# A change to a kernel

A Trainium2 kernel in Tile. Each change is traced through the code before it is run; then its result is given, and at the end why.

## The inputs

From the reference program:

~~~python
D_MODEL = 1024
BATCH = 1
SEQ = 256
DEPTH = 2
CTX_LEN = 256
GRID_W = 64
N_HEADS = 16
HEAD_DIM = D_MODEL // N_HEADS
D_FF = 2816
N_MIXERS = 2
NA_KH_MAX = 8
NA_KW = 16
NA_QC = 16
NA_KBW = 2 * NA_KW
CONV_W = 3
ROPE_BASE = 10000.0
N_MOD = 9
N_NA_LAYERS = (DEPTH + N_MIXERS - 1) // N_MIXERS
N_CONV_LAYERS = DEPTH // N_MIXERS
DN_ALPHA = (2.0 * DEPTH) ** 0.25
DN_BETA = (8.0 * DEPTH) ** -0.25
LN_EPS = 1e-6
kernel_name = "hybrid_natten_shortconv_deepnorm_dit"
_drawn_inputs = setup_inputs
def setup_inputs(seed: int = 0) -> dict:
    key = jax.random.key(seed)
    ks = jax.random.split(key, 16)
    D, F = D_MODEL, D_FF
    def nrm(k, shape, s):
        return jax.random.normal(k, shape, jnp.float32) * s
    return {
        "x": nrm(ks[0], (BATCH, SEQ, D), 1.0),
        "c": nrm(ks[1], (BATCH, D), 1.0),
        "ctx": nrm(ks[2], (BATCH, CTX_LEN, D), 1.0),
        "c_ctx": nrm(ks[3], (D,), 1.0),
        "ada_w": nrm(ks[4], (DEPTH, D, N_MOD * D), 0.5 * D ** -0.5),
        "ada_b": nrm(ks[5], (DEPTH, N_MOD * D), 0.02),
        "ln_g": 1.0 + nrm(ks[6], (DEPTH, 3, D), 0.02),
        "ln_b": nrm(ks[7], (DEPTH, 3, D), 0.02),
        "ffn_w_in": nrm(ks[8], (DEPTH, 2, D, 2 * F), D ** -0.5),
        "ffn_w_out": nrm(ks[9], (DEPTH, 2, F, D), DN_BETA * F ** -0.5),
        "na_w_qkv": nrm(ks[10], (N_NA_LAYERS, D, 3 * D), D ** -0.5),
        "na_w_out": nrm(ks[11], (N_NA_LAYERS, D, D), DN_BETA * D ** -0.5),
        "na_rpb": nrm(ks[12], (N_NA_LAYERS, N_HEADS, 2 * NA_KH_MAX - 1, 2 * NA_KW - 1), 0.1),
        "sc_w_in": nrm(ks[13], (N_CONV_LAYERS, D, 3 * D), D ** -0.5),
        "sc_conv": nrm(ks[14], (N_CONV_LAYERS, CONV_W, D), CONV_W ** -0.5),
        "sc_w_out": nrm(ks[15], (N_CONV_LAYERS, D, D), DN_BETA * D ** -0.5),
    }
def setup_inputs(seed=0):
    import zlib
    import numpy as np
    out = dict(_drawn_inputs(seed))
    spreads = {}
    factors = {'ctx': 200.0, 'ada_b': 4.438, 'na_rpb': 64.0, 'c_ctx': 8.0}
    for name, (base, spread) in spreads.items():
        noise = np.random.default_rng([zlib.crc32(name.encode()), seed]).standard_normal(out[name].shape)
        drawn = base * np.exp(spread * noise) if base else spread * noise
        out[name] = jnp.asarray(drawn.astype(out[name].dtype))
    for name, factor in factors.items():
        out[name] = (out[name] * factor).astype(out[name].dtype)
    return out
~~~

## The kernel

This version passes the check below.

~~~python
from contextlib import ExitStack
from itertools import islice
import concourse.bass as bass
import concourse.tile as tile
from concourse import mybir
from concourse.masks import make_identity
from concourse._compat import with_exitstack
F32 = mybir.dt.float32
F32R = mybir.dt.float32r
AF = mybir.ActivationFunctionType
ALU = mybir.AluOpType
AX = mybir.AxisListType
PSUM = bass.MemoryType.PSUM
P = 128
D = 1024
FF = 2816
KC = D // P
NH = 16
HD = 64
ALPHA = float((2.0 * 2) ** 0.25)
EPS = 1e-6
NP = FF // 256
UK = 2
KU = KC // UK
UN = UK * 512
NACT = 38
S2 = 7
WB = (4, 6, 6)
PB = {"mm": 3, "at": 3, "tp": 2}
W_EARLY = 60
ADA_LATE = 100
LN_EARLY = 60
LEAD = 6
XAT = 1
LN_LAG = 5
G_LAG = 3
@with_exitstack
def backbone_kernel(
    ctx: ExitStack,
    tc: tile.TileContext,
    x, c, ctxt, c_ctx, ada_w, ada_b, ln_g, ln_b,
    ffn_w_in, ffn_w_out, na_w_qkv, na_w_out, na_rpb_rev,
    sc_w_in, sc_conv, sc_w_out, rope_tab, win_mask, out,
):
    nc = tc.nc
    sync = nc.sync
    cp = ctx.enter_context(tc.tile_pool(name="cp", bufs=1))
    wp = ctx.enter_context(tc.tile_pool(name="wp", bufs=3))
    ap = ctx.enter_context(tc.tile_pool(name="ap", bufs=NACT))
    sp = ctx.enter_context(tc.tile_pool(name="sp", bufs=2))
    pp = ctx.enter_context(tc.tile_pool(name="pp", bufs=4, space=PSUM))
    ctx.enter_context(tc.manual_schedule(engines={mybir.EngineType.PE}))
    phase = tc.tile_pool(name="ph0", bufs=1)
    hp = phase.__enter__()
    uid = [0]
    w_early = [0]
    ext = [0, 0]
    ada_late = [0]
    def nm(s):
        uid[0] += 1
        return f"{s}_{uid[0]}"
    def act(dt=F32, s="a"):
        return ap.tile([P, 512], dt, tag="act", name=nm(s))
    def bank(tag, s):
        return pp.tile([P, 512], F32, tag=tag, bufs=PB[tag], name=nm(s))
    def mmb(s="mm", t=0):
        return bank("at" if t % 2 else "mm", s)
    def tpb(s="tp"):
        return bank("tp", s)
    def split(src, hi, lo):
        nc.scalar.activation(hi, src, AF.Copy)
        nc.vector.tensor_tensor(out=lo, in0=src, in1=hi.bitcast(F32), op=ALU.subtract)
    clock = [0]
    waiting = []
    background = [None, 0.0, 0.0]
    class Late:
        def __init__(self, n, fn):
            self.due, self.fn, self.val, self.done = clock[0] + n, fn, None, False
            waiting.append(self)
        def get(self):
            if not self.done:
                self.done = True
                waiting.remove(self)
                self.val = self.fn()
            return self.val
    def settle():
        while waiting:
            waiting[0].get()
    def bg_step():
        with tc.high_priority(offset=-ada_late[0]):
            if next(background[0], 0) == 0:
                background[0] = None
    def tick(n=1):
        clock[0] += n
        for w in [w for w in waiting if w.due <= clock[0]]:
            w.get()
        background[2] += background[1] * n
        while background[0] is not None and background[2] >= 1:
            background[2] -= 1
            bg_step()
    def set_background(gen, rate):
        background[:] = [gen, rate, 0.0]
    def drain():
        while background[0] is not None:
            bg_step()
    def mmu(ps, ops, first, last):
        n = len(ops)
        for i, (lh, ll, rh, rl) in enumerate(ops):
            nc.tensor.matmul(ps, lh, rh, start=first and i == 0, stop=False)
            nc.tensor.matmul(ps, lh, rl, start=False, stop=False)
        for i, (lh, ll, rh, rl) in enumerate(ops):
            nc.tensor.matmul(ps, ll, rh, start=False, stop=last and i == n - 1)
    def wunit(srcs, kn, s):
        raw = wp.tile([P, UN], F32, tag="wr", bufs=WB[0], name=nm(s + "r"))
        ext[1] += 1
        if ext[0] and ext[1] % 4 == 0:
            hi = hp.tile([P, UN], F32R, tag="whx", bufs=2, name=nm(s + "h"))
            lo = hp.tile([P, UN], F32R, tag="wlx", bufs=2, name=nm(s + "l"))
        else:
            hi = wp.tile([P, UN], F32R, tag="wh", bufs=WB[1], name=nm(s + "h"))
            lo = wp.tile([P, UN], F32R, tag="wl", bufs=WB[2], name=nm(s + "l"))
        rv, hv, lv = (t[:, :kn * 512].rearrange("p (a b) -> p a b", a=kn) for t in (raw, hi, lo))
        with tc.high_priority(offset=w_early[0]):
            for src, c in srcs:
                sync.dma_start(rv[:, :, c:c + src.shape[2]], src)
            split(raw[:, :kn * 512], hi[:, :kn * 512], lo[:, :kn * 512])
        return hv, lv
    def wrows(w, r0, n, c0, s):
        src = w[r0:r0 + n * P, c0:c0 + 512].rearrange("(k p) n -> p k n", p=P)
        return wunit([(src, 0)], n, s)
    def wpair(w, u, c0, c1, s):
        if c1 == c0 + 256:
            return wrows(w, u * UK * P, UK, c0, s)
        src = w[u * UK * P:(u + 1) * UK * P, :].rearrange("(k p) n -> p k n", p=P)
        return wunit([(src[:, :, c0:c0 + 256], 0), (src[:, :, c1:c1 + 256], 256)], UK, s)
    ident = cp.tile([P, P], F32, tag="ident", name="ident")
    make_identity(nc, ident)
    lnc = cp.tile([P, 2], F32, tag="lnc", name="lnc")
    nc.gpsimd.memset(lnc[:, 0:1], EPS)
    nc.gpsimd.memset(lnc[:, 1:2], -0.5)
    cst = cp.tile([P, KC, 32], F32, tag="cst", name="cst")
    nc.vector.memset(cst, 0.0)
    warm = cp.tile([1, 1], F32, tag="warm", name="warm")
    nc.gpsimd.memset(warm, 0.0)
    nc.scalar.activation(warm, warm, AF.Silu)
    crow = cp.tile([16, P], F32, tag="crow", name="crow")
    sync.dma_start(crow[0:8], c[0].rearrange("(a b) -> a b", b=P))
    sync.dma_start(crow[8:16], c_ctx.rearrange("(a b) -> a b", b=P))
    pt = tpb("ctp")
    nc.tensor.transpose(pt[:, 0:16], crow, ident[0:16, 0:16])
    nc.scalar.activation(cst[:, :, 0:2], pt[:, 0:16].rearrange("p (v k) -> p k v", v=2), AF.Silu)
    ones = cp.tile([P, 32], F32, tag="ones", name="ones")
    nc.vector.memset(ones, 1.0)
    sel = cp.tile([P, 4], F32, tag="sel", name="sel")
    idv = ident.rearrange("p (o m e) -> p o m e", o=2, m=2)
    nc.vector.tensor_tensor(out=sel.rearrange("p (m v) -> p m v", m=2), in0=idv[:, 0, :, 0:2],
                            in1=idv[:, 1, :, 0:2], op=ALU.add)
    win_sb = cp.tile([P, 64], F32, tag="wmask", name="wmask")
    rope = cp.tile([P, 2, 4, HD], F32, tag="rope", name="rope")
    scr = [tc.dram_tile([2, 9 * D], F32, name=f"scr{i}") for i in range(2)]
    bscr = tc.dram_tile([NH, 64, 7, 64], F32, name="bscr")
    def ada(vecs):
        acc = {}
        for l, m in dict.fromkeys((l, m) for l, m, _ in vecs):
            for k in range(KC):
                w = hp.tile([P, D], F32, tag="ar", bufs=3, name=nm("ar"))
                sync.dma_start(w, ada_w[l, k * P:(k + 1) * P, m * D:(m + 1) * D])
                for i, vec in enumerate(vecs):
                    if vec[:2] != (l, m):
                        continue
                    if k == 0:
                        acc[i] = [hp.tile([P, 512], F32, tag="acc", bufs=4, name=nm("acc")) for _ in range(2)]
                    sc = cst[:, k, vec[2]:vec[2] + 1]
                    for h in range(2):
                        src, a = w[:, h * 512:(h + 1) * 512], acc[i][h]
                        if k == 0:
                            nc.vector.tensor_scalar(a, src, sc, None, op0=ALU.mult)
                        else:
                            nc.vector.scalar_tensor_tensor(out=a, in0=src, scalar=sc, in1=a,
                                                           op0=ALU.mult, op1=ALU.add)
                yield 1
        n = 2 * len(vecs)
        bt = hp.tile([P, 512], F32, tag="adab", name=nm("adab"))
        for i, (l, m, v) in enumerate(vecs):
            sync.dma_start(bt[64 * i:64 * i + 64],
                           bass.AP(ada_b.tensor, ada_b.offset + (l * 9 + m) * D, [[512, 2], [0, 32], [1, 512]]))
        yield 1
        yield 1
        yield 1
        rows = hp.tile([P, 512], F32, tag="adar", name=nm("adar"))
        ps = tpb("ada")
        for i in range(len(vecs)):
            for h in range(2):
                j = 2 * i + h
                nc.tensor.matmul(ps[32 * j:32 * j + 32, :], ones, acc[i][h], start=True, stop=True)
        nc.vector.tensor_tensor(out=rows[:32 * n], in0=ps[:32 * n], in1=bt[:32 * n], op=ALU.add)
        for i, (l, m, v) in enumerate(vecs):
            sync.dma_start(scr[l][v, m * D:(m + 1) * D].rearrange("(a b) -> a b", b=512),
                           rows[64 * i:64 * i + 64:32, :])
        yield 1
    def stream(*groups):
        for g in groups:
            yield from ada(g)
    def row_bc(src, half, s):
        t = act(F32, s)
        sync.dma_start(t, bass.AP(src.tensor, src.offset + half * 512, [[0, P], [1, 512]]))
        return t
    def mod_rows(l, m, s):
        return [row_bc(scr[l][0, m * D:(m + 1) * D], h, s) for h in range(2)]
    def ln_rows(l, i):
        return ([row_bc(ln_g[l, i], h, "lng") for h in range(2)],
                [row_bc(ln_b[l, i], h, "lnb") for h in range(2)])
    def fold_cols(l, v, m, ln):
        r = sp.tile([32, P], F32, tag="mrow", bufs=2, name=nm("mrow"))
        for i, src in enumerate((scr[l][v, (m + 1) * D:(m + 2) * D], scr[l][v, m * D:(m + 1) * D],
                                 ln_g[ln[0], ln[1]], ln_b[ln[0], ln[1]])):
            sync.dma_start(r[8 * i:8 * i + 8], src.rearrange("(a b) -> a b", b=P))
        def rest():
            ps = tpb("mcT")
            nc.tensor.transpose(ps[:, 0:32], r, ident[0:32, 0:32])
            c = sp.tile([P, 6, KC], F32, tag="gcol", bufs=2, name=nm("gcol"))
            nc.vector.tensor_copy(c[:, 0:4].rearrange("p a b -> p (a b)"), ps[:, 0:32])
            nc.vector.scalar_tensor_tensor(out=c[:, 4], in0=c[:, 0], scalar=1.0, in1=c[:, 2], op0=ALU.add, op1=ALU.mult)
            nc.vector.scalar_tensor_tensor(out=c[:, 5], in0=c[:, 0], scalar=1.0, in1=c[:, 3], op0=ALU.add, op1=ALU.mult)
            nc.vector.tensor_tensor(out=c[:, 5], in0=c[:, 5], in1=c[:, 1], op=ALU.add)
            return c[:, 4], c[:, 5]
        return Late(6, rest)
    def residual(ps, xt, gate, wgt, alpha, stats=None):
        t = sp.tile([P, 512], F32, tag="tmp", bufs=3, name=nm("res"))
        nc.vector.scalar_tensor_tensor(out=t, in0=ps, scalar=wgt, in1=gate, op0=ALU.mult, op1=ALU.mult)
        if alpha is None:
            nc.vector.tensor_tensor(out=xt, in0=xt, in1=t, op=ALU.add)
        else:
            nc.vector.scalar_tensor_tensor(out=xt, in0=xt, scalar=alpha, in1=t, op0=ALU.mult, op1=ALU.add)
        if stats is not None:
            nc.vector.bn_stats(stats, xt)
    def stat_tile():
        return sp.tile([P, 2, 6], F32, tag="stats", bufs=6, name=nm("st"))
    def finish_stats(st):
        mv = sp.tile([P, 2], F32, tag="mv", bufs=6, name=nm("mv"))
        nc.vector.bn_aggr(mv, st)
        rs = sp.tile([P, 1], F32, tag="rs", bufs=6, name=nm("rs"))
        nc.gpsimd.tensor_tensor(out=rs, in0=mv[:, 1:2], in1=lnc[:, 0:1], op=ALU.add)
        nc.gpsimd.tensor_tensor(out=rs, in0=rs, in1=lnc[:, 1:2], op=ALU.pow)
        return mv, rs
    def modulated(z, mv, rs, GB, lag):
        for h in range(2):
            nc.vector.tensor_scalar(z[h], z[h], mv[:, 0:1], rs, op0=ALU.subtract, op1=ALU.mult)
        def rest():
            G, B = GB.get()
            res = []
            for h in range(2):
                ps = tpb("hT")
                for k in range(4):
                    nc.tensor.transpose(ps[:, k * P:(k + 1) * P], z[h][:, k * P:(k + 1) * P], ident)
                t = sp.tile([P, 512], F32, tag="s2", bufs=S2, name=nm("h"))
                with tc.high_priority(offset=LN_EARLY):
                    for k in range(4):
                        nc.scalar.activation(t[:, k * P:(k + 1) * P], ps[:, k * P:(k + 1) * P], AF.Identity,
                                             bias=B[:, 4 * h + k:4 * h + k + 1], scale=G[:, 4 * h + k:4 * h + k + 1])
                    hi, lo = act(F32R, "hTh"), act(F32R, "hTl")
                    split(t, hi, lo)
                res.append((hi, lo))
            return res
        return Late(lag, rest)
    def hsl(hT, k):
        hi, lo = hT.get()[k // 4]
        s = (k % 4) * P
        return hi[:, s:s + P], lo[:, s:s + P]
    def lead_in(np):
        r = range(KU)
        o = [(0, 0, u) for u in r] + [(0, 1, u) for u in r[:2]] + [(1, 0, u) for u in r] + [(1, 1, u) for u in r[:2]]
        o += [(t, 1, u) for u in r[2:] for t in range(2)]
        return o + [(t, p, u) for p in range(2, np) for u in r for t in range(2)]
    def panels(cols, w, hTs, order, done, s):
        units, banks = {}, {}
        for t, p, u in order:
            if (p, u) not in units:
                units[p, u] = wpair(w, u, *cols[p], s)
            if (t, p) not in banks:
                banks[t, p] = mmb(s, t)
            hi, lo = units[p, u]
            ops = [(*hsl(hTs[t], UK * u + i), hi[:, i], lo[:, i]) for i in range(UK)]
            mmu(banks[t, p], ops, u == 0, u == KU - 1)
            if u == KU - 1:
                done(p, t, banks.pop((t, p)))
            yield
            tick()
    def run(gen):
        for _ in gen:
            pass
    def gated(func, finish, s):
        part, res = {}, []
        def done(p, t, bk):
            g = sp.tile([P, 256], F32, tag="s2", bufs=S2, name=nm("sil"))
            nc.scalar.activation(g, bk[:, 0:256], func)
            nc.vector.tensor_tensor(out=g, in0=g, in1=bk[:, 256:512], op=ALU.mult)
            part[p, t] = g
            if t == 1:
                def rest():
                    ps = tpb(s)
                    for i in range(2):
                        g = part.pop((p, i))
                        for j in range(2):
                            nc.tensor.transpose(ps[:, j * 256 + i * P:j * 256 + (i + 1) * P], g[:, j * P:(j + 1) * P], ident)
                    return finish(p, ps)
                res.append(Late(G_LAG, rest))
        return done, res
    def order_skew(nu):
        u = [(n, i) for n in range(2) for i in range(nu)]
        o = []
        for i in range(len(u) + LEAD):
            if i < len(u):
                o.append((0, *u[i]))
            if i >= LEAD:
                o.append((1, *u[i - LEAD]))
        return o
    def order_late(nu):
        e = nu - 1
        banks = ((0, 0), (0, 1), (1, 0))
        o = [(t, n, u) for t, n in banks for u in range(e - 1)]
        o += [(t, n, u) for u in (e - 1, e) for t, n in banks]
        return o + [(1, 1, u) for u in range(nu)]
    def out_gemm(w, lhs, nk, order, evac, s, wrow0=0):
        nu = -(-nk // UK)
        units, banks = {}, {}
        for t, n, u in order:
            k0, kn = u * UK, min(UK, nk - u * UK)
            if (n, u) not in units:
                units[n, u] = wrows(w, wrow0 + k0 * P, kn, n * 512, s)
            if (t, n) not in banks:
                banks[t, n] = mmb(s, t)
            hi, lo = units[n, u]
            mmu(banks[t, n], [(*lhs(k0 + i, t), hi[:, i], lo[:, i]) for i in range(kn)], u == 0, u == nu - 1)
            if u == nu - 1:
                with tc.high_priority(offset=LN_EARLY):
                    evac(t, n, banks[t, n])
            yield
            tick()
    w_in, w_out = ffn_w_in[0, 0], ffn_w_out[0, 0]
    ab0 = [hp.tile([P, 512], F32, tag="acc", bufs=4, name=nm("ab0")) for _ in range(2)]
    for h in range(2):
        nc.vector.memset(ab0[h], 0.0)
        sync.dma_start(ab0[h][0:64], bass.AP(ada_b.tensor, ada_b.offset + h * 512, [[D, 2], [0, 32], [1, 512]]))
    xt = []
    for t in range(4):
        if t < 2:
            xt.append([act(F32, "x") for _ in range(2)])
        else:
            big = hp.tile([P, 2, 512], F32, tag="pt", bufs=4, name=nm("xc"))
            xt.append([big[:, 0], big[:, 1]])
    mcol = cp.tile([P, KC, 2, 2], F32, tag="mcol", name="mcol")
    hT0 = []
    def start_quarter(q):
        ps = tpb("ada")
        for k2 in range(KC // 2):
            w = hp.tile([P, D], F32, tag="ar", bufs=3, name=nm("ar")).rearrange("p (k m c) -> p k m c", k=2, m=2)
            for i in range(2):
                k = 2 * k2 + i
                sync.dma_start(w[:, i], bass.AP(ada_w.tensor, ada_w.offset + k * P * 9 * D + q * 256,
                                                [[9 * D, P], [D, 2], [1, 256]]))
            for j in range(4):
                i, m = j // 2, j % 2
                nc.tensor.matmul(ps[32 * j:32 * j + 32, 0:256], cst[:, 2 * k2 + i, :], w[:, i, m, :],
                                 start=(k2 == 0), stop=(k2 == KC // 2 - 1))
            if k2 % 2:
                yield
            if k2 == XAT:
                for t in range(4):
                    src = x[0] if t < 2 else ctxt[0]
                    sync.dma_start(xt[t][q // 2][:, (q % 2) * 256:(q % 2 + 1) * 256],
                                   src[(t % 2) * P:(t % 2 + 1) * P, q * 256:(q + 1) * 256])
        rows = sp.tile([P, 256], F32, tag="s2", bufs=S2, name=nm("rows"))
        nc.vector.tensor_tensor(out=rows, in0=ps[:, 0:256], in1=ab0[q // 2][:, (q % 2) * 256:(q % 2 + 1) * 256], op=ALU.add)
        def xT(k):
            px = tpb("xT")
            for t in range(4):
                nc.tensor.transpose(px[:, t * P:(t + 1) * P], xt[t][k // 4][:, (k % 4) * P:(k % 4 + 1) * P], ident)
            return px
        def mod(k, px):
            t = sp.tile([P, 512], F32, tag="s2", bufs=S2, name=nm("h"))
            for v in range(2):
                nc.vector.tensor_scalar(t[:, v * 256:(v + 1) * 256], px[:, v * 256:(v + 1) * 256],
                                        mcol[:, k, 1, v:v + 1], mcol[:, k, 0, v:v + 1], op0=ALU.mult, op1=ALU.add)
            hi, lo = act(F32R, "h0h"), act(F32R, "h0l")
            split(t, hi, lo)
            hT0.append((hi, lo))
        px = xT(2 * q)
        yield
        pc = tpb("mc")
        for i in range(2):
            nc.tensor.matmul(pc[:, 4 * i:4 * i + 4], rows[:, i * P:(i + 1) * P], sel, start=True, stop=True)
        pv = pc[:, 0:8].rearrange("p (k m v) -> p k m v", k=2, m=2)
        nc.vector.tensor_copy(mcol[:, 2 * q:2 * q + 2, 0, :], pv[:, :, 0, :])
        nc.vector.tensor_scalar(mcol[:, 2 * q:2 * q + 2, 1, :], pv[:, :, 1, :], 1.0, None, op0=ALU.add)
        mod(2 * q, px)
        yield
        mod(2 * q + 1, xT(2 * q + 1))
        yield
    def f0_mm(ps, units, j, z, ks):
        s = slice(z * 256 + j * P, z * 256 + (j + 1) * P)
        for k in ks:
            hi, lo = units[k // UK]
            lh, ll = hi[:, k % UK, s], lo[:, k % UK, s]
            nc.tensor.matmul(ps, lh, hT0[k][0], start=(k == 0), stop=False)
            nc.tensor.matmul(ps, lh, hT0[k][1], start=False, stop=False)
            nc.tensor.matmul(ps, ll, hT0[k][0], start=False, stop=(k == KC - 1))
    def f0_gate(bk):
        t = sp.tile([P, 512], F32, tag="s2", bufs=S2, name=nm("sil0"))
        nc.scalar.activation(t, bk[0], AF.Silu)
        nc.vector.tensor_tensor(out=t, in0=t, in1=bk[1], op=ALU.mult)
        hi, lo = act(F32R, "gh"), act(F32R, "gl")
        split(t, hi, lo)
        return hi, lo
    def w1(p, us=range(KU)):
        return [wpair(w_in, u, p * 256, FF + p * 256, "w1") for u in us]
    def bias_scratch():
        wm = win_sb.unsqueeze(1).to_broadcast([P, 7, 64])
        for h2 in range(NH // 2):
            raw = sp.tile([P, 7, 64], F32, tag="s2", bufs=S2, name=nm("braw"))
            for i in range(2):
                sync.dma_start(raw[64 * i:64 * i + 64],
                               bass.AP(na_rpb_rev.tensor, na_rpb_rev.offset + (2 * h2 + i) * 465 + 4 * 31 - 48,
                                       [[1, 64], [31, 7], [1, 64]]))
            bt = sp.tile([P, 7, 64], F32, tag="s2", bufs=S2, name=nm("bprep"))
            nc.vector.tensor_tensor(out=bt, in0=raw[:, :, ::-1], in1=wm, op=ALU.add)
            sync.dma_start(bscr[2 * h2:2 * h2 + 2].rearrange("h c a b -> (h c) a b"), bt)
    u0, u1 = [], []
    b0 = [[mmb("f0", z) for z in range(2)] for _ in range(2)]
    b1 = [mmb("f0", z) for z in range(2)]
    run(start_quarter(0))
    for q in range(4):
        nxt = start_quarter(q + 1) if q < 3 else iter(())
        u0 += w1(0, [q])
        u1 += w1(1, [q])
        ks = (2 * q, 2 * q + 1)
        for bk, un, j, z in [(b0[j][z], u0, j, z) for j in range(2) for z in range(2)] + [(b1[z], u1, 0, z) for z in range(2)]:
            f0_mm(bk, un, j, z, ks)
            next(nxt, 0)
        run(nxt)
    sync.dma_start(win_sb, win_mask)
    sync.dma_start(rope, rope_tab.rearrange("(t p) a b -> p t a b", p=P))
    w_early[0] = W_EARLY
    set_background(stream([(0, 2, 0), (0, 2, 1)], [(0, 3, 0), (0, 3, 1)], [(0, 4, 0), (0, 4, 1)],
                          [(0, 5, 0), (0, 6, 0)], [(0, 7, 0), (0, 8, 0)], [(1, 0, 0)]), 0.45)
    ada_late[0] = 0
    stats, gates, hTs = {}, [], {}
    GB = None
    parts = ((0, 4), (4, 8), (8, NP))
    for fh, (p0, p1) in enumerate(parts):
        gT = []
        for p in range(p0, p1):
            units = u0 if p == 0 else u1 if p == 1 else w1(p)
            for j in range(2):
                if p == 0:
                    bk = b0[j]
                elif p == 1 and j == 0:
                    bk = b1
                else:
                    bk = []
                    for z in range(2):
                        bk.append(mmb("f0", z))
                        for k in range(0, KC, 2):
                            f0_mm(bk[z], units, j, z, (k, k + 1))
                            tick()
                gT.append(f0_gate(bk))
        if fh == 0:
            bias_scratch()
            for v in range(2):
                big = hp.tile([P, 2, 512], F32, tag="pt", bufs=4, name=nm("gate"))
                sync.dma_start(big.rearrange("p a b -> p (a b)"),
                               bass.AP(scr[0].tensor, scr[0][v, 2 * D:3 * D].offset, [[0, P], [1, D]]))
                gates.append([big[:, 0], big[:, 1]])
            background[1] = 0.4
            ada_late[0] = ADA_LATE
        def evac(t, n, bank, fh=fh):
            if fh < 2:
                residual(bank, xt[t][n], gates[t // 2][n], 0.5, None if fh else ALPHA)
                return
            if n == 0:
                stats[t] = stat_tile()
            residual(bank, xt[t][n], gates[t // 2][n], 0.5, None, stats[t][:, n])
            if n == 1:
                mv, rs = finish_stats(stats[t])
                hTs[t] = modulated(xt[t], mv, rs, GB[t // 2], LN_LAG + (1 if t else 0))
        if fh == 2:
            drain()
            GB = [fold_cols(0, v, 3, (0, 0)) for v in range(2)]
        nk = 2 * (p1 - p0)
        order = [(t, n, u) for n in range(2) for t in range(4) for u in range(nk // UK)]
        run(out_gemm(w_out, lambda k, t: (gT[k][0][:, t * P:(t + 1) * P], gT[k][1][:, t * P:(t + 1) * P]),
                     nk, order, evac, "w2", wrow0=p0 * 256))
    def new_x(l, i):
        lnr = ln_rows(l, i)
        for t in range(2):
            for h in range(2):
                nc.vector.tensor_tensor(out=xt[t][h], in0=xt[t][h], in1=lnr[0][h], op=ALU.mult)
                nc.vector.tensor_tensor(out=xt[t][h], in0=xt[t][h], in1=lnr[1][h], op=ALU.add)
    def sub_end(w, lhs, nk, l, i, gm, wgt, nxt, s, order):
        gate = mod_rows(l, gm, "gate")
        lnr = None if nxt else ln_rows(l, i)
        GB = fold_cols(nxt[0], 0, nxt[1], (l, i)) if nxt else None
        st, hTs = {}, [None, None]
        def evac(t, n, bank):
            if n == 0:
                st[t] = stat_tile()
            residual(bank, xt[t][n], gate[n], wgt, ALPHA, st[t][:, n])
            if n == 1:
                mv, rs = finish_stats(st[t])
                if nxt:
                    hTs[t] = modulated(xt[t], mv, rs, GB, LN_LAG + t)
                else:
                    for h in range(2):
                        nc.vector.scalar_tensor_tensor(out=xt[t][h], in0=xt[t][h], scalar=mv[:, 0:1], in1=lnr[0][h],
                                                       op0=ALU.subtract, op1=ALU.mult)
                    for h in range(2):
                        nc.vector.scalar_tensor_tensor(out=xt[t][h], in0=xt[t][h], scalar=rs, in1=lnr[1][h],
                                                       op0=ALU.mult, op1=ALU.add)
                        sync.dma_start(out[0, t * P:(t + 1) * P, h * 512:(h + 1) * 512], xt[t][h])
        return out_gemm(w, lhs, nk, order, evac, s), hTs, (lambda: new_x(l, i))
    def lhs_T(tl):
        def f(k, t):
            s = (k % 2) * 256 + t * P
            g = tl[k // 2]
            hi, lo = g.get() if isinstance(g, Late) else g
            return hi[:, s:s + P], lo[:, s:s + P]
        return f
    def ffn(hTs, later, l, j, i, gm, nxt):
        def finish(p, ps):
            hi, lo = act(F32R, "gh"), act(F32R, "gl")
            split(ps, hi, lo)
            return hi, lo
        done, gT = gated(AF.Silu, finish, "gT")
        def done2(p, t, bk):
            done(p, t, bk)
            if p == 1 and t == 1:
                later()
        run(panels([(p * 256, FF + p * 256) for p in range(NP)], ffn_w_in[l, j], hTs, lead_in(NP), done2, "w1"))
        drain()
        g, hTs, later = sub_end(ffn_w_out[l, j], lhs_T(gT), 2 * NP, l, i, gm, 0.5, nxt, "w2", order_skew(NP))
        run(g)
        return hTs, later
    def roped(src, t, which, nh):
        n = nh * HD
        C = rope[:, t, 2 * which, :]
        S = rope[:, t, 2 * which + 1, :].rearrange("p (a b e) -> p a b e", a=2, b=2)
        r1 = sp.tile([P, n], F32, tag="s2", bufs=S2, name=nm("r1"))
        r2 = sp.tile([P, n], F32, tag="tmp", bufs=3, name=nm("r2"))
        nc.vector.tensor_tensor(out=r1.rearrange("p (h d) -> p h d", h=nh), in0=src.rearrange("p (h d) -> p h d", h=nh),
                                in1=C.unsqueeze(1).to_broadcast([P, nh, HD]), op=ALU.mult)
        bv = src.rearrange("p (h a b e) -> p h a b e", h=nh, a=2, b=2)
        rv = r2.rearrange("p (h a b e) -> p h a b e", h=nh, a=2, b=2)
        for b in range(2):
            nc.vector.tensor_tensor(out=rv[:, :, :, b, :], in0=bv[:, :, :, 1 - b, :],
                                    in1=S[:, :, b, :].unsqueeze(1).to_broadcast([P, nh, 2, 16]), op=ALU.mult)
        nc.vector.tensor_tensor(out=r1, in0=r1, in1=r2, op=ALU.add)
        return r1
    def bias_tile(h, qt):
        bt = hp.tile([P, 256], F32, tag="bias", bufs=6, name=nm("bias"))
        for i in range(2):
            r = 2 * qt + i
            bias_dma[:] = [sync.dma_start(bt[64 * i:64 * i + 64], bscr[h, :, 3 - r:7 - r, :].rearrange("c a b -> c (a b)"))]
        return bt
    w_qkv = na_w_qkv[0]
    def tile_panel(c0, c1, hl, s, each):
        units = []
        for t, hT in enumerate(hl):
            bk = mmb(s)
            for u in range(KU):
                if t == 0:
                    units.append(wpair(w_qkv, u, c0, c1, s))
                hi, lo = units[u]
                mmu(bk, [(*hsl(hT, UK * u + i), hi[:, i], lo[:, i]) for i in range(UK)], u == 0, u == KU - 1)
                if u == KU - 1:
                    each(t, bk)
                yield
                tick()
    def kv_quarter(g, res):
        krs, v = [], []
        vt = [(act(F32R, "vh"), act(F32R, "vl")) for _ in range(2)]
        def each(t, bk):
            if t < 2:
                krs.append(roped(bk[:, 0:256], t, 1, 4))
            else:
                r1 = sp.tile([P, 256], F32, tag="s2", bufs=S2, name=nm("kc"))
                nc.scalar.activation(r1, bk[:, 0:256], AF.Copy)
                krs.append(r1)
            s = slice((t % 2) * 256, (t % 2) * 256 + 256)
            vh, vl = vt[t // 2]
            split(bk[:, 256:512], vh[:, s], vl[:, s])
            v.append((vh[:, s], vl[:, s]))
        yield from tile_panel(D + g * 256, 2 * D + g * 256, [hTs[t] for t in range(4)], "wkv", each)
        def rest():
            kT = []
            for j in range(2):
                ps = tpb("kT")
                for t in range(4):
                    nc.tensor.transpose(ps[:, t * P:(t + 1) * P], krs[t][:, j * P:(j + 1) * P], ident)
                hi, lo = act(F32R, "kTh"), act(F32R, "kTl")
                split(ps, hi, lo)
                kT.append((hi, lo))
            return kT
        res.append((Late(1, rest), v))
    def q_half(g, res):
        qrs = []
        yield from tile_panel(g * 512, g * 512 + 256, [hTs[0], hTs[1]], "wq", lambda t, bk: qrs.append(roped(bk, t, 0, 8)))
        def rest():
            qT = []
            for j in range(2):
                ps = tpb("qT")
                for i in range(2):
                    for t in range(2):
                        nc.tensor.transpose(ps[:, i * 256 + t * P:i * 256 + (t + 1) * P],
                                            qrs[t][:, (2 * j + i) * P:(2 * j + i + 1) * P], ident)
                hi, lo = act(F32R, "qTh"), act(F32R, "qTl")
                split(ps, hi, lo)
                qT.append((hi, lo))
            return qT
        res.append(Late(2, rest))
    oT = []
    bias_dma = []
    KV, Q = [], []
    def scores(h, qt):
        bt = bias_tile(h, qt)
        S = bank("at", "S")
        hq = h % 8
        p0 = 64 * (h % 2)
        ch = hq // 2
        qh, ql = Q[h // 8].get()[ch // 2]
        qs = slice((ch % 2) * 256 + qt * P, (ch % 2) * 256 + (qt + 1) * P)
        kh, kl = KV[h // 4][0].get()[(h % 4) // 2]
        ps = slice(p0, p0 + 64)
        mmu(S, [(qh[ps, qs], ql[ps, qs], kh[ps, :], kl[ps, :])], True, True)
        nc.vector.tensor_tensor(out=S[:, 0:256], in0=S[:, 0:256], in1=bt, op=ALU.add)
        mx = hp.tile([P, 3], F32, tag="mx", bufs=6, name=nm("mx"))
        nc.vector.tensor_reduce(out=mx[:, 0:1], in_=S, axis=AX.X, op=ALU.max, negate=True)
        pr = hp.tile([P, 512], F32, tag="pr", bufs=3, name=nm("pr"))
        nc.scalar.activation(pr, S, AF.Exp, bias=mx[:, 0:1], accum_out=mx[:, 1:2])
        nc.vector.reciprocal(mx[:, 2:3], mx[:, 1:2])
        nc.scalar.activation(pr, pr, AF.Copy, scale=mx[:, 2:3])
        return pr
    PT = {}
    def probs_T(h, qt, pr):
        if qt == 0:
            PT[h] = [hp.tile([P, 4, 256], F32R, tag="pt", bufs=4, name=nm("pT")) for _ in range(2)]
        pth, ptl = PT[h]
        pt = tpb("PT")
        for k in range(4):
            nc.tensor.transpose(pt[:, k * P:(k + 1) * P], pr[:, k * P:(k + 1) * P], ident)
        split(pt.rearrange("p (k q) -> p k q", k=4), pth[:, :, qt * P:(qt + 1) * P], ptl[:, :, qt * P:(qt + 1) * P])
    def values(h):
        pth, ptl = PT.pop(h)
        p0, hl = 64 * (h % 2), h % 4
        v = KV[h // 4][1]
        o = mmb("o")
        mmu(o[0:64, 0:256], [(*(z[:, hl * 64:(hl + 1) * 64] for z in v[k]), pth[:, k], ptl[:, k]) for k in range(4)], True, True)
        gch = h // 2
        if len(oT) <= gch // 2:
            pool = (lambda s: hp.tile([P, 512], F32R, tag="oT", bufs=6, name=nm(s))) if len(oT) < 3 else (lambda s: act(F32R, s))
            oT.append((pool("oTh"), pool("oTl")))
        oh, ol = oT[gch // 2]
        cs = slice((gch % 2) * 256, (gch % 2) * 256 + 256)
        nc.scalar.activation(oh[p0:p0 + 64, cs], o[0:64, 0:256], AF.Copy)
        nc.vector.tensor_tensor(out=ol[p0:p0 + 64, cs], in0=o[0:64, 0:256], in1=oh[p0:p0 + 64, cs].bitcast(F32),
                                op=ALU.subtract)
    phase.__exit__(None, None, None)
    phase = tc.tile_pool(name="ph1", bufs=1)
    hp = phase.__enter__()
    run(kv_quarter(0, KV))
    run(q_half(0, Q))
    new_x(0, 0)
    def filler():
        yield from kv_quarter(1, KV)
        yield from q_half(1, Q)
        yield from kv_quarter(2, KV)
        yield from kv_quarter(3, KV)
    def last_filler():
        with tc.issue_after(bias_dma[-1].ins):
            gen, nh, lt = sub_end(na_w_out[0], lhs_T(oT), KC, 0, 1, 5, 1.0, (0, 6), "wo", order_late(KU))
        box.extend([nh, lt])
        yield from gen
    box = []
    fill = filler()
    rate = [2.8] * 6 + [3.2] * 8 + [2.2] * 8 + [9.9] * 2 + [1.0] * 12
    credit = 0.0
    steps = [(h, qt) for h in range(NH) for qt in range(2)]
    prs = {}
    LAG = 2
    fin = None
    def fill_some(n):
        for _ in range(n):
            if next(fill, 0) == 0:
                break
    for i in range(len(steps) + LAG + 1):
        if i < len(steps):
            prs[i] = scores(*steps[i])
        credit += rate[min(i, len(rate) - 1)]
        n = int(credit)
        credit -= n
        if i >= 24 and fin is None:
            run(fill)
            fin = last_filler()
            fill = islice(fin, 9)
        fill_some((n + 1) // 2)
        if 0 <= i - LAG < len(steps):
            probs_T(*steps[i - LAG], prs.pop(i - LAG))
        fill_some(n // 2)
        j = i - LAG - 1
        if j >= 0 and steps[j][1] == 1:
            values(steps[j][0])
    run(fill)
    run(fin)
    phase.__exit__(None, None, None)
    hTs, later = box
    phase = tc.tile_pool(name="ph2", bufs=1)
    hp = phase.__enter__()
    ext[0] = 1
    set_background(stream([(1, 1, 0), (1, 2, 0)], [(1, 3, 0)]), 0.35)
    hTs, later = ffn(hTs, later, 0, 1, 2, 8, (1, 0))
    set_background(stream([(1, 4, 0), (1, 5, 0)], [(1, 6, 0)]), 0.35)
    hTs, later = ffn(hTs, later, 1, 0, 0, 2, (1, 3))
    set_background(stream([(1, 7, 0)]), 0.4)
    srow = cp.tile([24, P], F32, tag="srow", name="srow")
    sync.dma_start(srow, sc_conv[0].rearrange("j (k p) -> (j k) p", p=P))
    taps = cp.tile([P, 3, KC], F32, tag="taps", name="taps")
    def taps_rest():
        ps = tpb("scT")
        nc.tensor.transpose(ps[:, 0:24], srow, ident[0:24, 0:24])
        nc.vector.tensor_copy(taps.rearrange("p j k -> p (j k)"), ps[:, 0:24])
    taps_late = Late(8, taps_rest)
    w = sc_w_in[0]
    bT = [None] * 4
    bs = {}
    def conv(n, ps):
        taps_late.get()
        y = sp.tile([P, 512], F32, tag="s2", bufs=S2, name=nm("y"))
        for j in range(2):
            k = 2 * n + j
            u = ps[:, j * 256:(j + 1) * 256]
            yj = y[:, j * 256:(j + 1) * 256]
            nc.vector.tensor_scalar(yj, u, taps[:, 1, k:k + 1], None, op0=ALU.mult)
            nc.vector.scalar_tensor_tensor(out=yj[:, 1:256], in0=u[:, 0:255], scalar=taps[:, 0, k:k + 1],
                                           in1=yj[:, 1:256], op0=ALU.mult, op1=ALU.add)
            nc.vector.scalar_tensor_tensor(out=yj[:, 0:255], in0=u[:, 1:256], scalar=taps[:, 2, k:k + 1],
                                           in1=yj[:, 0:255], op0=ALU.mult, op1=ALU.add)
        nc.vector.tensor_tensor(out=y, in0=y, in1=bT[n].get(), op=ALU.mult)
        hi, lo = act(F32R, "yh"), act(F32R, "yl")
        split(y, hi, lo)
        return hi, lo
    cdone, yT = gated(AF.Copy, lambda p, ps: conv(p - 2, ps), "uT")
    def done(p, t, bk):
        if p >= 2:
            return cdone(p, t, bk)
        b = sp.tile([P, 512], F32, tag="s2", bufs=S2, name=nm("bs"))
        nc.scalar.activation(b, bk, AF.Copy)
        bs[p, t] = b
        if t == 1:
            for j in range(2):
                def rest(j=j):
                    ps = tpb("bT")
                    for i in range(2):
                        for t in range(2):
                            nc.tensor.transpose(ps[:, i * 256 + t * P:i * 256 + (t + 1) * P],
                                                bs[p, t][:, (2 * j + i) * P:(2 * j + i + 1) * P], ident)
                    b = act(F32, "bT")
                    nc.scalar.activation(b, ps, AF.Copy)
                    return b
                bT[2 * p + j] = Late(G_LAG, rest)
            if p == 1:
                later()
    cols = [(0, 256), (512, 768)] + [(D + n * 256, 2 * D + n * 256) for n in range(4)]
    run(panels(cols, w, hTs, lead_in(6), done, "wc"))
    drain()
    set_background(stream([(1, 8, 0)]), 0.35)
    g, hTs, later = sub_end(sc_w_out[0], lhs_T(yT), KC, 1, 1, 5, 1.0, (1, 6), "wo", order_late(KU))
    run(g)
    ffn(hTs, later, 1, 1, 2, 8, None)
    settle()
    phase.__exit__(None, None, None)
_INS = ["x", "c", "ctx", "c_ctx", "ada_w", "ada_b", "ln_g", "ln_b", "ffn_w_in", "ffn_w_out",
        "na_w_qkv", "na_w_out", "na_rpb", "sc_w_in", "sc_conv", "sc_w_out"]
def _shape_constants():
    import numpy as np
    t = np.arange(256)
    inv = 10000.0 ** (-np.arange(16) / 16)
    ar = (t // 64)[:, None] * inv[None]
    ac = (t % 64)[:, None] * inv[None]
    cos = np.stack([np.cos(ar), np.cos(ac)], 1).astype(np.float32)
    sin = np.stack([np.sin(ar), np.sin(ac)], 1).astype(np.float32)
    C = np.stack([cos, cos], 2).reshape(256, 64)
    S = np.stack([-sin, sin], 2).reshape(256, 64)
    q = np.float32(0.125)
    rope = np.stack([C * q, S * q, C, S], 1).astype(np.float32)
    qc = np.arange(64)
    w0 = np.clip(qc - 8, 0, 48)
    ok = (qc[None] >= w0[:, None]) & (qc[None] < w0[:, None] + 16)
    m = np.where(ok, 0.0, -1e30).astype(np.float32)
    return rope, np.concatenate([m, m], 0)
def kernel(**inputs):
    import numpy as np
    import concourse.bacc as bacc
    from concourse.bass_utils import run_bass_kernel_spmd
    nc = bacc.Bacc("TRN2", target_bir_lowering=False, num_devices=1)
    arrays, args = {}, []
    def add(name, a):
        a = np.ascontiguousarray(a)
        arrays[f"in_{name}_dram"] = a
        args.append(nc.dram_tensor(f"in_{name}_dram", a.shape, mybir.dt.from_np(a.dtype), kind="ExternalInput").ap())
    for name in _INS:
        a = np.asarray(inputs[name])
        if name == "na_rpb":
            a = a[0, :, :, ::-1]
        add(name, a)
    rope, mask = _shape_constants()
    add("rope", rope)
    add("mask", mask)
    args.append(nc.dram_tensor("out_0_dram", (1, 256, D), F32, kind="ExternalOutput").ap())
    with tile.TileContext(nc) as tc:
        backbone_kernel(tc, *args)
    r = run_bass_kernel_spmd(nc, [arrays], core_ids=[0])
    return r.results[0]["out_0_dram"]
~~~

## The check

Each version is built for the chip and then run in the instruction-level simulator with its race detector on. The run must end, and the outputs must be finite and agree with the reference within bounds. A version can fail by a data race, a semaphore race, a deadlock, NaN or inf, wrong values, a read of memory that it has not written, or a refusal by the build. The simulator fills memory that was never written with NaN and refuses most reads of bytes that still belong to an earlier tile. Tile gives a tile its slot at its first write; tiles of one tag take their slots in the order in which the code first writes them, while other ready work may be reordered; a deadlock over slots is found when the kernel is built. The race detector takes semaphore waits and drains, with what follows from them, as order. Queue order serves between TensorE's matmuls and transposes, except in the row-tile case below; on another engine it does not order a compute instruction's write after an earlier compute instruction's read, whatever the distance. It also counts as data races, when nothing orders them, two engines on one PSUM bank and 32-partition quadrant, reads included; two matmuls from different row tiles of one tiling mode into one bank and quadrant; and two Pool instructions in which different Q7 cores both read or both write the same 16 partitions, the cores being counted from each operand's start partition. A wait on an engine's compute instruction covers its earlier compute instructions. Most reads of SBUF or PSUM bytes last written under another tensor's name are refused, padding included.

## Change 1, to the kernel above

~~~diff
--- before.py
+++ after.py
@@ -32,6 +32,10 @@
 LN_EARLY = 60
 LEAD = 6
 XAT = 1
+A_LAG = 3
+A_PRE = 4
+NX_AT = 6
+R0, R1, R2, R3 = 2.8, 3.2, 2.2, 1.0
 LN_LAG = 5
 G_LAG = 3
 @with_exitstack
@@ -556,7 +560,7 @@
         nc.vector.tensor_tensor(out=r1, in0=r1, in1=r2, op=ALU.add)
         return r1
     def bias_tile(h, qt):
-        bt = hp.tile([P, 256], F32, tag="bias", bufs=6, name=nm("bias"))
+        bt = hp.tile([P, 256], F32, tag="bias", bufs=4, name=nm("bias"))
         for i in range(2):
             r = 2 * qt + i
             bias_dma[:] = [sync.dma_start(bt[64 * i:64 * i + 64], bscr[h, :, 3 - r:7 - r, :].rearrange("c a b -> c (a b)"))]
@@ -634,7 +638,7 @@
         nc.vector.tensor_tensor(out=S[:, 0:256], in0=S[:, 0:256], in1=bt, op=ALU.add)
         mx = hp.tile([P, 3], F32, tag="mx", bufs=6, name=nm("mx"))
         nc.vector.tensor_reduce(out=mx[:, 0:1], in_=S, axis=AX.X, op=ALU.max, negate=True)
-        pr = hp.tile([P, 512], F32, tag="pr", bufs=3, name=nm("pr"))
+        pr = hp.tile([P, 512], F32, tag="pr", bufs=4, name=nm("pr"))
         nc.scalar.activation(pr, S, AF.Exp, bias=mx[:, 0:1], accum_out=mx[:, 1:2])
         nc.vector.reciprocal(mx[:, 2:3], mx[:, 1:2])
         nc.scalar.activation(pr, pr, AF.Copy, scale=mx[:, 2:3])
@@ -666,9 +670,8 @@
     phase.__exit__(None, None, None)
     phase = tc.tile_pool(name="ph1", bufs=1)
     hp = phase.__enter__()
+    run(q_half(0, Q))
     run(kv_quarter(0, KV))
-    run(q_half(0, Q))
-    new_x(0, 0)
     def filler():
         yield from kv_quarter(1, KV)
         yield from q_half(1, Q)
@@ -681,17 +684,20 @@
         yield from gen
     box = []
     fill = filler()
-    rate = [2.8] * 6 + [3.2] * 8 + [2.2] * 8 + [9.9] * 2 + [1.0] * 12
+    rate = [R0] * 6 + [R1] * 8 + [R2] * 8 + [9.9] * 2 + [R3] * 12
     credit = 0.0
     steps = [(h, qt) for h in range(NH) for qt in range(2)]
     prs = {}
-    LAG = 2
+    LAG = A_LAG
     fin = None
     def fill_some(n):
         for _ in range(n):
             if next(fill, 0) == 0:
                 break
+    fill_some(A_PRE)
     for i in range(len(steps) + LAG + 1):
+        if i == NX_AT:
+            new_x(0, 0)
         if i < len(steps):
             prs[i] = scores(*steps[i])
         credit += rate[min(i, len(rate) - 1)]
~~~

### Trace

**Step 1. The diff in order.**
- New constants: A_LAG 3, A_PRE 4, NX_AT 6, R0..R3 (same numbers as the old rate list).
- `bias_tile`: tag "bias" in SBUF, bufs 6 to 4.
- `scores`: tag "pr", bufs 3 to 4.
- `q_half(0)` now runs before `kv_quarter(0)`. `new_x(0, 0)` leaves this spot; it touches xt and four "act" row tiles.
- `LAG` 2 to 3: `probs_T` and `values` are issued one iteration later (tags "pr", "pt", "mm").
- `fill_some(A_PRE)`: four filler steps before the loop.
- `new_x(0, 0)` now runs at i == 6, ahead of `scores`.

**Step 2. Space.** "bias" is 256 fp32 = 1024 bytes, so two fewer saves 2048. "pr" is 512 fp32 = 2048 bytes, so one more adds 2048. The ph1 total is unchanged.

**Step 3. Can the "pr" and "bias" rings stall with LAG 3?** `scores(i)` writes pr i; `probs_T(i)` is issued in iteration i+3 after `scores(i+3)`. Pr 4 needs pr 0, whose transposes are issued at i=3, before `scores(4)`. Four slots suffice. A bias tile ends at its DVE add, so four suffice. PT: at i=7, `probs_T(4)` opens head 2 while heads 0 and 1 hold at most four "pt" tiles; `values(0)` was issued at i=5, so two are free. These rings close.

**Step 4. Does the later new_x break data?** `modulated` transposes z inside `rest`, which `hsl` forces through `hTs[t].get()`. `q_half(0)` forces t = 0 and 1 before the loop, so those transposes read xt before new_x in code, and Tile tracks the write after read. The next xt use is `residual` inside `last_filler`, at i ≥ 24. Values stay right. `Q[0]` is appended when its generator ends, and its Late fires or is fetched by `get()`. No name is read before it is produced.

**Step 5. "act" slots, limit 38.** Live through the whole filler: xt 4, and hTs 4 tiles × 2 halves × hi/lo = 16, since `kv_quarter(3)` still reads them all. That is 20. Each kv quarter adds vt 4 and kT 4; each q half adds qT 4. After both first runs: 20 + 8 + 4 = 32.
Last readers: kT0[0] (heads 0, 1) is `scores(3)`; kT0[1] and qT0[0] (heads 0 to 3) are `scores(7)`; kT1[0] (heads 4, 5) is `scores(11)`; vt0 is `values(3)`, issued at j=7, so now i = 11. oT tiles come from hp for the first three pairs.

**Step 6. Filler numbering.** Cumulative steps are 4 + floor(credit sum): i=0 gives 6, 1 gives 9, 2 gives 12, 3 gives 15, 5 gives 20, 7 gives 27, 8 gives 30, 9 gives 33, 10 gives 36, with i=4 and 6 open by one through rounding. kv1 is #1 to #16, q1 #17 to #24, kv2 #25 to #40. kT1 is made by Late(1) at #18, qT1 by Late(2) at #27.

**Step 7. First suspicion: is there a slot for kT1?** #18 falls at i=4 or 5, after `scores(3)` in TensorE order. 32 + 4 (vt1) + 4 (kT1) − 2 (kT0[0]) = 38. It fits exactly.

**Step 8. Second suspicion: the four rows of new_x at i=6.** 38 are live. The rows must wait until `scores(7)` releases kT0[1] and qT0[0], four slots. Between i=6 and `scores(7)`, does TensorE need anything behind the rows? Only `scores(6)`, kv1/q1 steps before #25 and `probs_T(3)`; qT1 comes at #27, after `scores(7)`. The rows therefore load, the DVE ops run, and the rows are released. This wait resolves.

**Step 9. State after qT1 (#27, end of i=7).** xt 4, hTs 16, vt0 4, vt1 4, kT1 4, qT0[1] 2, qT1 4 = 38. The ring is full. The next "act" first write is vt2[0] hi, in `split(bk[:, 256:512], vh[:, s], vl[:, s])` after #28, at i=8. The slots that can free first belong to kT1[0] (`scores(11)`) or vt0 (`values(3)`), both at i = 11.

**Step 10. Can TensorE reach i = 11?** `tile_panel` takes `bk = mmb(s)`, tag "mm", 3 banks, and a bank is held until its V half is split. kv2 t=0 uses #25 to #28 and is held waiting for vt2[0]. t=1 uses #29 to #32 and goes to the same vt2[0], so it is held too. t=2 opens at #33.
At i=9, n = 3: `fill_some(2)` issues #31 and #32, then `probs_T(6)`, then `fill_some(1)` issues #33, which takes the third bank. Then j = 9−4 = 5, steps[5] = (2, 1), so `values(2)` is issued and calls `o = mmb("o")`, a fourth "mm" bank.
The bank of t=2 is unfinished: #34 to #36 are in i=10, behind `values(2)`. Banks t=0 and t=1 wait for an act slot. `manual_schedule` fixes the TensorE order, so `scores(10)` and `scores(11)` cannot overtake `values(2)`.
The cycle: `values(2)` waits for an "mm" bank, held by the kv2 splits, which wait for an act slot, held until `scores(11)` or `values(3)`, which stand behind `values(2)`.

**Step 11. Does the count disagree with the passing version?** There, no 4 is added and LAG is 2. The ring is also full at vt2[0], but #28 is at i=9 and #33 at i=11, while `values(3)` is at i=10. It takes the third bank and frees four act slots before t=2 opens. The arithmetic agrees with that version passing. The prefill moved #33 to i=9, and LAG 3 moved `values(3)` to i=11.

**Step 12. Could rounding or reordering save it?** The credit sums are 23.2, 26.4 and 29.6 at i = 7, 8, 9, far from integers. Priorities reorder DVE and ScalarE work only, and the first writes of a tag keep code order. `values(1)` at i=7 has already released its bank, and that is included.

**Step 13. Weighing.** No data race or value fault appeared, and space is unchanged. The slot cycle at `values(2)` in i=9 is present on every schedule and would be found when the kernel is built. The forecast is a deadlock.

Verdict before the run: it deadlocks (chance of passing: 4 in 100).

### Result

The version deadlocked.

~~~text
DeadlockException: Deadlock detected!
Tile wkvh_836_4422 (needed by I-4426, InstActivation from kernel.py::75) is waiting for a slot of tag 'wh' of pool 'wp' (bufs=6); all of that tag's slots are held by wkvh_757_4041, wkvh_763_4063, wkvh_772_4094, wkvh_780_4136, wkvh_823_4371, wkvh_832_4402.
Tile wor_960_5008 (needed by I-5011, InstDMACopy from kernel.py::129) is waiting for a slot of tag 'wr' of pool 'wp' (bufs=4); all of that tag's slots are held by wkvr_835_4421, wkvr_842_4448, wor_940_4924, wor_949_4958.
Tile vh_751_4035 (needed by I-4154, InstActivation from kernel.py::75) is waiting for a slot of tag 'act' of pool 'ap' (bufs=38); all of that tag's slots are held by hTh_561_3161, hTh_565_3175, hTh_573_3225, hTh_577_3239, hTh_591_3299, hTh_595_3313, hTh_608_3364, hTh_612_3378, hTl_562_3162, hTl_566_3176, hTl_574_3226, hTl_578_3240, hTl_592_3300, hTl_596_3314, hTl_609_3365, hTl_613_3379, kTh_713_3872, kTh_716_3881, kTl_714_3873, kTl_717_3882, qTh_631_3451, qTh_766_4080, qTh_769_4089, qTl_632_3452, qTl_767_4081, qTl_770_4090, vh_616_3406, vh_618_3408, vh_648_3580, vh_650_3582, vl_617_3407, vl_61 [cut]
Tile bias_854_4508 (needed by I-4509, InstDMACopy from kernel.py::566) is waiting for a slot of tag 'bias' of pool 'ph1' (bufs=4); all of that tag's slots are held by bias_797_4241, bias_803_4284, bias_813_4351, bias_838_4434.
Tile o_796_4226 (needed by I-4227, InstMatmult from kernel.py::113) is waiting for a slot of tag 'mm' of pool 'pp' (bufs=3); all of that tag's slots are held by wkv_755_4039, wkv_784_4156, wkv_795_4219.
If the tiles on a line above must be live at the same time, raise bufs= for their tag or give some of them another tag.
  line 824, in kernel: with tile.TileContext(nc) as tc:
~~~

## Trying a fix

Step 10 found it: `o_796` is the output bank of `values(2)`, the three "mm" holders `wkv_755`, `wkv_784`, `wkv_795` are kv2's banks, and `vh_751` is vt2[0], without an "act" slot among 38. The filler must open its third bank only after `values(2)`.

~~~diff
--- before.py
+++ after.py
@@ -36,5 +36,5 @@
 A_PRE = 4
 NX_AT = 6
-R0, R1, R2, R3 = 2.8, 3.2, 2.2, 1.0
+R0, R1, R2, R3 = 2.8, 2.7, 2.2, 1.0
 LN_LAG = 5
 G_LAG = 3
~~~

With prefill and LAG kept, the filler reaches #31 at i=9 and #34 at i=10. So #33 follows `values(2)`, and #37 follows `scores(11)`, which frees two "act" slots for vt2[0]. `values(3)` then frees four. #41 comes at i=13, before `scores(16)` needs KV[2]; #57 comes at i=20, before `scores(24)`. The second kT2 pair can wait for #42, which frees the first half of hTs[0]. A stall there is the main remaining risk; a pass is likely. Chance of passing: 86 in 100.

The patched version passed the check.

The run confirms that the slot cycle is gone; the patched version was not run on a chip. It does not test the iteration counts one by one. "must open its third bank only after `values(2)`" is too strict: giving vt2[0] two "act" slots without waiting for work behind `values(2)` would also break the cycle. The patch cures the fault for the check: prefill, LAG 3 and the later `new_x` stay. It gives up the old filler pace of 3.2, issuing steps later against `scores`.

## Why change 1 failed

The deciding rule, from the slot rule given with the check: a tile waits for a slot at its first write, and work behind it in a fixed order cannot free one. Before the change, `values(3)` stood in iteration 10, ahead of filler step 33 in iteration 11, so its bank was free and it could release vt0.

On a chip. The build stops while the instructions are being ordered, so no program exists and nothing reaches a chip.

The trace in hindsight. Steps 9 and 10 decided it, and hold. The recount of credits (27, 30, 33 at i = 7, 8, 9) and of step 11 agrees.

Step 12 is false where it says "Priorities reorder DVE and ScalarE work only". `manual_schedule` names only `PE`, and `wunit` puts `sync.dma_start` under `high_priority`, so DMA issue can be reordered too. The cycle is unaffected.

Step 5 is too wide where it counts all 16 hTs tiles as "Live through the whole filler": `hTs[0]` is last read at #44, so its four tiles are free while kv3 still runs. That is long after `values(2)`, so the count in step 9 stands.

The first result settles the rounding and reordering doubt of step 12. That the wait of new_x at i == 6 resolves (step 8) fits the patched version, which keeps it there and passes.

To carry over. When a change moves filler work earlier or consumers later in a fixed TensorE order, recount every shared ring together, here "act" and "mm", at the iteration where the next consumer needs a bank, and check whether the instruction that frees a full ring stands behind it.
